# A change to a kernel

A Trainium2 kernel in Tile. Each change is traced through the code before it is run; then its result is given, and at the end why.

## The inputs

From the reference program:

~~~python
D_MODEL = 1024
BATCH = 1
SEQ = 512
DEPTH = 2
N_HEADS = 16
HEAD_DIM = D_MODEL // N_HEADS
D_FF = ((8 * D_MODEL // 3 + 127) // 128) * 128
CONV_WIDTH = 3
Q_BLOCK = 128
N_MIXERS = 2
N_MOD = 6
RMS_EPS = 1e-6
N_SB_LAYERS = (DEPTH + 1) // 2
N_FOX_LAYERS = DEPTH // 2
kernel_name = "hybrid_stickbreak_fox_convffn"
_drawn_inputs = setup_inputs
def setup_inputs(seed: int = 0) -> dict:
    key = jax.random.key(seed)
    ks = jax.random.split(key, 20)
    f32 = jnp.float32
    d, f, h = D_MODEL, D_FF, N_HEADS
    def nrm(k, shape, s):
        return jax.random.normal(k, shape, f32) * s
    return {
        "x": nrm(ks[0], (BATCH, SEQ, d), 1.0),
        "c": nrm(ks[1], (BATCH, d), 1.0),
        "w_mod": nrm(ks[2], (DEPTH, d, N_MOD * d), 0.5 * d ** -0.5),
        "b_mod": nrm(ks[3], (DEPTH, N_MOD * d), 0.02),
        "g_mix_pre": 1.0 + nrm(ks[4], (DEPTH, d), 0.05),
        "g_mix_post": 1.0 + nrm(ks[5], (DEPTH, d), 0.05),
        "w_qkv": nrm(ks[6], (DEPTH, d, 3 * d), d ** -0.5),
        "w_o": nrm(ks[7], (DEPTH, d, d), d ** -0.5),
        "w_fg": nrm(ks[8], (N_FOX_LAYERS, d, h), d ** -0.5),
        "b_fg": 3.0 + nrm(ks[9], (N_FOX_LAYERS, h), 0.5),
        "g_ffn_pre": 1.0 + nrm(ks[10], (DEPTH, d), 0.05),
        "g_ffn_post": 1.0 + nrm(ks[11], (DEPTH, d), 0.05),
        "w_ffn_gate": nrm(ks[12], (DEPTH, d, f), d ** -0.5),
        "w_ffn_up": nrm(ks[13], (DEPTH, d, f), d ** -0.5),
        "w_conv": nrm(ks[14], (DEPTH, CONV_WIDTH, f), CONV_WIDTH ** -0.5),
        "b_conv": nrm(ks[15], (DEPTH, f), 0.02),
        "w_ffn_down": nrm(ks[16], (DEPTH, f, d), f ** -0.5),
    }
def setup_inputs(seed=0):
    import zlib
    import numpy as np
    out = dict(_drawn_inputs(seed))
    spreads = {}
    factors = {'g_ffn_post': 2.927, 'b_conv': 7.668}
    for name, (base, spread) in spreads.items():
        noise = np.random.default_rng([zlib.crc32(name.encode()), seed]).standard_normal(out[name].shape)
        drawn = base * np.exp(spread * noise) if base else spread * noise
        out[name] = __import__('jax').numpy.asarray(drawn.astype(out[name].dtype))
    for name, factor in factors.items():
        out[name] = (out[name] * factor).astype(out[name].dtype)
    return out
~~~

## The kernel

This version passes the check below.

~~~python
from contextlib import ExitStack
import concourse.bass as bass
import concourse.tile as tile
from concourse import mybir
from concourse.masks import make_identity
from concourse._compat import with_exitstack
F32 = mybir.dt.float32
F32R = mybir.dt.float32r
BF16 = mybir.dt.bfloat16
AF = mybir.ActivationFunctionType
ALU = mybir.AluOpType
AX = mybir.AxisListType
P = 128
D = 1024
S = 512
NT = S // P
ND = D // P
NH = 16
HD = 64
NPAIR = NH // 2
F = 2816
NF = F // P
DEPTH = 2
EPS = 1e-6
BIG = 1e30
NS = 44
RES = 4
UNITS = [12] * 10 + [11] * 4 + [8, 7, 7]
SH_A, SC_A, GT_A, SH_F, SC_F, GT_F = range(6)
@with_exitstack
def trunk(ctx, tc, x, c, w_mod, b_mod, g_mix_pre, g_mix_post, w_qkv, w_o, w_fg, b_fg,
          g_ffn_pre, g_ffn_post, w_gate, w_up, w_conv, b_conv, w_down, out):
    nc = tc.nc
    cst = ctx.enter_context(tc.tile_pool(name="cst", bufs=1))
    sb = ctx.enter_context(tc.tile_pool(name="sb", bufs=1))
    pp = ctx.enter_context(tc.tile_pool(name="pp", bufs=8, space=bass.MemoryType.PSUM))
    dr = ctx.enter_context(tc.tile_pool(name="dr", bufs=1, space=bass.MemoryType.DRAM))
    serial = [0]
    def nm(s):
        serial[0] += 1
        return f"{s}_{serial[0]}"
    def bank(s="b"):
        return pp.tile([P, 512], F32, tag="bank", name=nm(s), bufs=8)
    def slot(s, dt=F32R):
        return sb.tile([P, 512], dt, tag="slot", name=nm(s), bufs=NS)
    def t2(s):
        return sb.tile([P, 512], F32, tag="t2", name=nm(s), bufs=4)
    def t4(s, dt=F32):
        return sb.tile([P, D], dt, tag="t4", name=nm(s), bufs=3)
    def tiny(s, n=1):
        return sb.tile([P, n], F32, tag=f"tiny{n}", name=nm(s), bufs=24)
    def junk():
        return sb.tile([P, 512], BF16, tag="junk", name=nm("junk"), bufs=1)
    idn = cst.tile([P, P], F32, name="idn")
    make_identity(nc, idn)
    idb = cst.tile([P, P], BF16, name="idb")
    nc.vector.tensor_copy(idb, idn)
    onesf = cst.tile([P, P], F32, name="onesf")
    nc.vector.memset(onesf, 1.0)
    ones = cst.tile([P, P], F32R, name="ones")
    nc.vector.tensor_copy(ones, onesf)
    mhalf = cst.tile([P, 1], F32, name="mhalf")
    nc.vector.memset(mhalf, -0.5)
    masks = []
    for name, fill, op in (("mask_strict", -BIG, ALU.is_gt), ("mask_causal", BIG, ALU.is_ge)):
        m = cst.tile([P, P], BF16, name=name)
        nc.vector.memset(m, 0.0)
        nc.gpsimd.affine_select(m, m, pattern=[[-1, P]], compare_op=op, fill=fill, base=0, channel_multiplier=1)
        masks.append(m)
    colA = cst.tile([P, P], F32, name="colA")
    colB = [cst.tile([P, 96], F32, name=f"colB{l}") for l in range(DEPTH)]
    rowsA = t2("rowsA")
    rowsB = t2("rowsB")
    nc.sync.dma_start(rowsB[88:96, :P], c.rearrange("b (r p) -> (b r) p", p=P))
    for l in range(DEPTH):
        nc.sync.dma_start(rowsA[64 * l : 64 * l + 48, :P], b_mod[l].rearrange("(r p) -> r p", p=P))
        nc.sync.dma_start(rowsA[64 * l + 48 : 64 * l + 56, :P], g_mix_pre[l].rearrange("(r p) -> r p", p=P))
        nc.sync.dma_start(rowsA[64 * l + 56 : 64 * l + 64, :P], g_ffn_pre[l].rearrange("(r p) -> r p", p=P))
        nc.sync.dma_start(rowsB[0:66, P * l : P * l + P], w_conv[l].rearrange("k (r p) -> (k r) p", p=P))
        nc.sync.dma_start(rowsB[66:88, P * l : P * l + P], b_conv[l].rearrange("(r p) -> r p", p=P))
    xs = cst.tile([P, NT, D], F32, name="xs")
    for t in range(NT):
        nc.sync.dma_start(xs[:, t, :], x[0, t * P : (t + 1) * P, :])
    ps = bank("pcol")
    nc.tensor.transpose(ps[:, :96], rowsB[:96, :P], idn[:96, :96])
    nc.vector.tensor_copy(colB[0], ps[:, :96])
    csil = cst.tile([P, ND], F32, name="csil")
    nc.scalar.activation(csil, colB[0][:, 88:96], AF.Sigmoid)
    nc.vector.tensor_tensor(csil, csil, colB[0][:, 88:96], op=ALU.mult)
    nc.tensor.transpose(ps[:, 128:256], rowsA[:, :P], idn)
    nc.vector.tensor_copy(colA, ps[:, 128:256])
    nc.tensor.transpose(ps[:, 256:344], rowsB[:88, P : 2 * P], idn[:88, :88])
    nc.vector.tensor_copy(colB[1][:, :88], ps[:, 256:344])
    made = {}
    def mod_part(l, comp):
        row = comp in (GT_A, GT_F)
        acc = sb.tile([P, D], F32, tag="acc", name=nm("acc"), bufs=1)
        lo_c = comp * D
        if row:
            nc.gpsimd.memset(acc, 0.0)
            nc.sync.dma_start(acc[0:1, :], b_mod[l : l + 1, lo_c : lo_c + D])
        for d in range(ND):
            w = t4("wm")
            nc.sync.dma_start(w, w_mod[l, d * P : (d + 1) * P, lo_c : lo_c + D])
            if d == 0 and not row:
                nc.vector.tensor_scalar(acc, w, csil[:, 0:1], None, op0=ALU.mult)
            else:
                nc.vector.scalar_tensor_tensor(acc, w, csil[:, d : d + 1], acc, op0=ALU.mult, op1=ALU.add)
            yield
        ah = t4("ah", F32R)
        nc.scalar.copy(ah, acc)
        al = t4("al", F32R)
        nc.vector.tensor_tensor(al, acc, ah.bitcast(F32), op=ALU.subtract)
        if row:
            res = sb.tile([P, D], F32, tag="gt", name=nm("gt"), bufs=2)
            gp = t4("gp")
            g = (g_mix_post if comp == GT_A else g_ffn_post)[l]
            nc.sync.dma_start(gp, g.rearrange("(o n) -> o n", o=1).to_broadcast([P, D]))
        else:
            res = cst.tile([P, ND], F32, name=nm("mc"))
        yield
        for h in range(2):
            cs = slice(512 * h, 512 * h + 512)
            ps = bank("pm")
            nc.tensor.matmul(ps, ones, ah[:, cs], start=True, stop=False)
            nc.tensor.matmul(ps, ones, al[:, cs], start=False, stop=True)
            if row:
                nc.vector.tensor_tensor(res[:, cs], ps, gp[:, cs], op=ALU.mult)
            else:
                t = t2("dg")
                nc.vector.tensor_tensor(t.rearrange("p (b k) -> p b k", b=4), ps.rearrange("p (b k) -> p b k", b=4),
                                        idn.unsqueeze(1).to_broadcast([P, 4, P]), op=ALU.mult)
                nc.vector.tensor_reduce(res[:, 4 * h : 4 * h + 4], t.rearrange("p (b k) -> p b k", b=4), axis=AX.X, op=ALU.add)
            yield
        if not row:
            nc.vector.tensor_tensor(res, res, colA[:, 64 * l + 8 * comp : 64 * l + 8 * comp + 8], op=ALU.add)
            if comp in (SC_A, SC_F):
                g0 = 64 * l + (48 if comp == SC_A else 56)
                nc.vector.scalar_tensor_tensor(res, res, 1.0, colA[:, g0 : g0 + 8], op0=ALU.add, op1=ALU.mult)
        made[l, comp] = res
    class Background:
        def __init__(self, parts):
            self.gens = [mod_part(*p) for p in parts]
        def step(self, n=1):
            while n and self.gens:
                try:
                    next(self.gens[0])
                    n -= 1
                except StopIteration:
                    self.gens.pop(0)
        def finish(self):
            while self.gens:
                self.step()
    def split(hi, lo, src):
        nc.scalar.copy(hi, src)
        nc.vector.tensor_tensor(lo, src, hi.bitcast(F32), op=ALU.subtract)
    def raw(src, inner):
        w = sb.tile([P, 1024], F32, tag="wf", name=nm("wf"), bufs=3)
        v = w.rearrange("p (a b) -> p a b", b=inner)
        nc.sync.dma_start(v, src)
        return w
    def w_tile(src, inner):
        w = raw(src, inner)
        hi = sb.tile([P, 1024], F32R, tag="wh", name=nm("wh"), bufs=3)
        lo = sb.tile([P, 1024], F32R, tag="wl", name=nm("wl"), bufs=3)
        split(hi, lo, w)
        return hi, lo
    def w_slots(src, inner):
        w = raw(src, inner)
        res = []
        for h in range(2):
            hi, lo = slot("sh"), slot("sl")
            split(hi, lo, w[:, 512 * h : 512 * h + 512])
            res.append((hi, lo))
        return res
    class Stream:
        def __init__(self):
            self.keys, self.fns, self.got, self.at = [], [], {}, 0
        def add(self, key, fn):
            self.keys.append(key)
            self.fns.append(fn)
        def upto(self, i):
            while self.at <= min(i, len(self.keys) - 1):
                self.got[self.keys[self.at]] = self.fns[self.at]()
                self.at += 1
        def need(self, key, ahead=2):
            i = self.keys.index(key)
            self.upto(i + ahead)
            return self.got[key]
    ws = Stream()
    for l in range(DEPTH):
        wq = w_qkv[l].rearrange("(d p) e -> p d e", p=P)
        for p in range(NPAIR):
            vs = [((l, "v", p // 2, i), wq[:, 4 * i : 4 * i + 4, 2 * D + p * P : 2 * D + p * P + 256], 256) for i in range(2) if p % 2 == 0]
            qks = [((l, "qk", p, j), wq[:, :, j * D + p * P : j * D + p * P + P], P) for j in range(2)]
            for key, src, inner in (vs + qks if p == 0 else qks + vs):
                ws.add(key, lambda src=src, inner=inner: w_tile(src, inner))
        for p in range(NPAIR):
            fn = w_tile if p < 3 else w_slots
            ws.add((l, "o", p), lambda fn=fn, l=l, p=p: fn(w_o[l, p * P : (p + 1) * P, :].unsqueeze(1), D))
        for f in range(NF):
            for j, w in enumerate((w_gate, w_up)):
                ws.add((l, "gu", f, j), lambda w=w, l=l, f=f: w_tile(
                    w[l].rearrange("(d p) e -> p d e", p=P)[:, :, f * P : (f + 1) * P], P))
        for f in range(NF):
            fn = w_tile if f < NF - RES else w_slots
            ws.add((l, "dn", f), lambda fn=fn, l=l, f=f: fn(w_down[l, f * P : (f + 1) * P, :].unsqueeze(1), D))
    def halves(w):
        if isinstance(w, tuple):
            return [(w[0][:, 512 * h : 512 * h + 512], w[1][:, 512 * h : 512 * h + 512]) for h in range(2)]
        return w
    def mm3(ps, lhs, rhs, first, last):
        (ah, al), (bh, bl) = lhs, rhs
        nc.tensor.matmul(ps, ah, bh, start=first, stop=False)
        nc.tensor.matmul(ps, ah, bl, start=False, stop=False)
        nc.tensor.matmul(ps, al, bh, start=False, stop=last)
    def rstd(parts):
        v = tiny("v")
        if len(parts) == 2:
            nc.vector.scalar_tensor_tensor(v, parts[0], EPS, parts[1], op0=ALU.add, op1=ALU.add)
        else:
            nc.vector.tensor_scalar(v, parts[0], EPS, None, op0=ALU.add)
        r = tiny("r")
        nc.gpsimd.tensor_tensor(r, v, mhalf, op=ALU.pow)
        return r
    def square(src):
        m = tiny("m")
        nc.scalar.activation(junk(), src, AF.Square, scale=1.0 / 32.0, accum_out=m)
        return m
    def new_ht():
        hi = sb.tile([P, ND, S], F32R, tag="hth", name=nm("hth"), bufs=1)
        lo = sb.tile([P, ND, S], F32R, tag="htl", name=nm("htl"), bufs=1)
        return hi, lo
    def block(ht, d, c0, c1):
        return ht[0][:, d, c0:c1], ht[1][:, d, c0:c1]
    def scaled(t):
        r = rstd([square(xs[:, t, 512 * h : 512 * h + 512]) for h in range(2)])
        xn = sb.tile([P, D], F32, tag="xn", name=nm("xn"), bufs=2)
        for h in range(2):
            nc.vector.tensor_scalar(xn[:, 512 * h : 512 * h + 512], xs[:, t, 512 * h : 512 * h + 512], r, None, op0=ALU.mult)
        return xn
    def modulated(t, xn, ht, gcol, shcol):
        ts_ = slice(t * P, (t + 1) * P)
        for h in range(2):
            ps = bank("pt")
            for j in range(4):
                d = 4 * h + j
                nc.tensor.transpose(ps[:, j * P : (j + 1) * P], xn[:, d * P : (d + 1) * P], idn)
            hf = t2("hf")
            for j in range(4):
                d = 4 * h + j
                js = slice(j * P, (j + 1) * P)
                nc.scalar.activation(hf[:, js], ps[:, js], AF.Identity, scale=gcol[:, d : d + 1], bias=shcol[:, d : d + 1])
            hi, lo = (x_[:, 4 * h : 4 * h + 4, ts_] for x_ in ht)
            hf = hf.rearrange("p (b k) -> p b k", b=4)
            nc.vector.tensor_copy(hi, hf)
            nc.vector.tensor_tensor(lo, hf, hi.bitcast(F32), op=ALU.subtract)
    def postnorm(t, banks, gt):
        r = rstd([square(b) for b in banks])
        for h in range(2):
            cs = slice(512 * h, 512 * h + 512)
            u = t2("u")
            nc.vector.scalar_tensor_tensor(u, banks[h], r, gt[:, cs], op0=ALU.mult, op1=ALU.mult)
            nc.vector.tensor_tensor(xs[:, t, cs], xs[:, t, cs], u, op=ALU.add)
    def proj(l, p, j, ht, scale, res, parts=((0, S),)):
        wh, wl = ws.need((l, "qk", p, j))
        ps = bank("pqk")
        for c0, c1 in parts:
            for d in range(ND):
                ds_ = slice(d * P, (d + 1) * P)
                mm3(ps[:, c0:c1], (wh[:, ds_], wl[:, ds_]), block(ht, d, c0, c1), d == 0, d == ND - 1)
                if c1 - c0 == S or d % 2:
                    yield
        hi, lo = slot("qh"), slot("ql")
        if scale is None:
            split(hi, lo, ps)
        else:
            nc.scalar.activation(hi, ps, AF.Copy, scale=scale)
            nc.vector.scalar_tensor_tensor(lo, ps, scale, hi.bitcast(F32), op0=ALU.mult, op1=ALU.subtract)
        res[p, j] = (hi, lo)
    def scores(l, hd, qb, q, k):
        r = slice(HD * hd, HD * hd + HD)
        n = (qb + 1) * P
        qs = slice(qb * P, n)
        ps = bank("ps")
        nc.tensor.matmul(ps[:, :n], q[0][r, qs], k[0][r, :n], start=True, stop=False)
        nc.tensor.matmul(ps[:, :n], q[0][r, qs], k[1][r, :n], start=False, stop=False)
        nc.tensor.matmul(ps[:, qs], idb, masks[l % 2], start=False, stop=False)
        nc.tensor.matmul(ps[:, :n], q[1][r, qs], k[0][r, :n], start=False, stop=True)
        return ps, n
    def stick(ps, n):
        bt, om = slot("bt", F32), slot("om", F32)
        nc.scalar.activation(om[:, :n], ps[:, :n], AF.Sigmoid, scale=-1.0)
        nc.scalar.activation(bt[:, :n], ps[:, :n], AF.Sigmoid)
        nc.vector.tensor_tensor_scan(om[:, :n][:, ::-1], om[:, :n][:, ::-1], om[:, :n][:, ::-1], 1.0, op0=ALU.mult, op1=ALU.bypass)
        nc.vector.tensor_tensor(bt[:, : n - 1], bt[:, : n - 1], om[:, 1:n], op=ALU.mult)
        return bt
    def fox(ps, n, cum):
        t = slot("fx", F32)
        m, s, r = tiny("mx"), tiny("sm"), tiny("rc")
        nc.vector.tensor_tensor_reduce(t[:, :n], ps[:, :n], cum[:, :n], 1.0, BIG, op0=ALU.add, op1=ALU.min, accum_out=m)
        nc.scalar.activation(t[:, :n], t[:, :n], AF.Exp, scale=-1.0, bias=m, accum_out=s)
        nc.vector.reciprocal(r, s)
        nc.vector.tensor_scalar(t[:, :n], t[:, :n], r, None, op0=ALU.mult)
        return t
    def transposed(probs):
        res = {}
        for kb in range(NT):
            n = (NT - kb) * P
            ps = bank("pa")
            for qb in range(NT - 1, kb - 1, -1):
                nc.tensor.transpose(ps[:, (qb - kb) * P : (qb - kb + 1) * P], probs[qb][:, kb * P : (kb + 1) * P], idn)
            if kb == 1:
                shared = slot("ah"), slot("al")
            hi, lo = (slot("ah"), slot("al")) if kb in (0, 2) else shared
            o = 384 if kb == 3 else 0
            hi, lo = hi[:, o : o + n], lo[:, o : o + n]
            split(hi, lo, ps[:, :n])
            res[kb] = (hi, lo)
            yield res
    def weighted(hd, v, at, o):
        po = bank("po")
        for kb in range(NT):
            vs = slice(kb * P, (kb + 1) * P)
            mm3(po[:, kb * P :], (v[0][:, vs], v[1][:, vs]), at[kb], kb == 0, kb == NT - 1)
            yield
        r = slice(HD * hd, HD * hd + HD)
        split(o[0][r, :], o[1][r, :], po[r, :])
    def values(l, g, t, ht, vt):
        w = [ws.need((l, "v", g, i)) for i in range(2)]
        ps = bank("pv")
        ts_ = slice(t * P, (t + 1) * P)
        for d in range(ND):
            c = slice(256 * (d % 4), 256 * (d % 4) + 256)
            mm3(ps[:, :256], block(ht, d, t * P, (t + 1) * P), (w[d // 4][0][:, c], w[d // 4][1][:, c]), d == 0, d == ND - 1)
            if d % 2:
                yield
        for j in range(2):
            if 2 * g + j not in vt:
                vt[2 * g + j] = (slot("vh"), slot("vl"))
            hi, lo = vt[2 * g + j]
            split(hi[:, ts_], lo[:, ts_], ps[:, j * P : (j + 1) * P])
    def forget(ht):
        w = sb.tile([P, ND * NH], F32, tag="fgw", name="fgw", bufs=1)
        nc.sync.dma_start(w.rearrange("p (d h) -> p d h", h=NH), w_fg[0].rearrange("(d p) h -> p d h", p=P))
        bcol = cst.tile([NH, 1], F32, name="bfg")
        nc.sync.dma_start(bcol, b_fg[0].rearrange("(h o) -> h o", o=1))
        wh = sb.tile([P, ND * NH], F32R, tag="fgh", name="fgh", bufs=1)
        wl = sb.tile([P, ND * NH], F32R, tag="fgl", name="fgl", bufs=1)
        split(wh, wl, w)
        ps = bank("pf")
        for d in range(ND):
            s = slice(d * NH, (d + 1) * NH)
            mm3(ps[:NH, :], (wh[:, s], wl[:, s]), block(ht, d, 0, S), d == 0, d == ND - 1)
        f, a, e = t2("f"), t2("a"), t2("e")
        f, a, e = f[:NH, :], a[:NH, :], e[:NH, :]
        nc.vector.tensor_scalar(f, ps[:NH, :], bcol, None, op0=ALU.add)
        nc.vector.scalar_tensor_tensor(a, f, -1.0, f, op0=ALU.mult, op1=ALU.max)
        nc.scalar.activation(e, a, AF.Exp, scale=-1.0)
        nc.scalar.activation(a, e, AF.Ln, bias=1.0)
        nc.vector.scalar_tensor_tensor(f, f, 0.0, a, op0=ALU.min, op1=ALU.subtract)
        nc.vector.tensor_tensor_scan(e, f, f, 0.0, op0=ALU.add, op1=ALU.bypass)
        cd = dr.tile([NH, S], F32, name="cumd")
        nc.sync.dma_start(cd, e)
        def get(h):
            b = slot("cum", F32)
            nc.sync.dma_start(b, cd[h : h + 1, :].to_broadcast([P, S]))
            return b
        return get
    class Filler:
        def __init__(self, gens):
            self.gens = list(gens)
        def run(self, n):
            while n > 0 and self.gens:
                try:
                    next(self.gens[0])
                    n -= 1
                except StopIteration:
                    self.gens.pop(0)
        def finish(self):
            self.run(1 << 30)
    def chain(*gens):
        for g in gens:
            yield from g
    def drain(g):
        for _ in g:
            pass
    def attention(l, qk, vt, ot, filler, units, bg):
        get = cums_of.get(l)
        late = None
        for h in range(NH + 1):
            p, hd = divmod(h, 2)
            done = [0, 0]
            def fill(n=1):
                done[0] += n
                u = (units[h] * min(done[0], 12) + 11) // 12 - done[1]
                done[1] += u
                filler.run(u)
            if h < NH and hd == 0:
                cums = [get(2 * p), get(2 * p + 1)] if get else None
                ot.append((slot("oh"), slot("ol")))
            probs, at = {}, None
            turned = transposed(late[0]) if late else None
            for qb in range(NT - 1, -1, -1):
                if h < NH:
                    ps, n = scores(l, hd, qb, qk[p, 0], qk[p, 1])
                    probs[qb] = stick(ps, n) if l % 2 == 0 else fox(ps, n, cums[hd])
                    fill()
                if turned:
                    at = next(turned)
                    fill()
            fill(2)
            if late:
                drain(turned)
                for i, _ in enumerate(weighted(late[1] % 2, vt[late[1] // 2], at, ot[late[1] // 2])):
                    if i % 2:
                        fill()
            fill(12)
            late = (probs, h)
            bg.step(3)
    bg = Background([(0, SC_A), (0, SH_A)])
    bg.finish()
    ht = new_ht()
    for t in range(NT):
        xn = scaled(t)
        modulated(t, xn, ht, made[0, SC_A], made[0, SH_A])
    cums_of = {}
    ready = lambda: None
    for l in range(DEPTH):
        bg = Background([(l, GT_A), (l, SC_F), (l, SH_F), (l, GT_F)])
        scale = -0.125 if l % 2 else 0.125
        vt, qk = {}, {}
        for t in range(NT - 1):
            drain(values(l, 0, t, ht, vt))
        first = proj(l, 0, 0, ht, scale, qk, ((0, 256), (256, 512)))
        for _ in range(4):
            next(first)
        ready()
        drain(values(l, 0, NT - 1, ht, vt))
        drain(first)
        drain(proj(l, 0, 1, ht, None, qk))
        if l % 2:
            cums_of[l] = forget(ht)
        banks = {}
        def project(t, ps_):
            ts_ = slice(t * P, (t + 1) * P)
            if t not in banks:
                banks[t] = [bank("po"), bank("po")]
            for p in ps_:
                w = halves(ws.need((l, "o", p)))
                for h in range(2):
                    mm3(banks[t][h], (ot[p][0][:, ts_], ot[p][1][:, ts_]), w[h], p == 0, p == NPAIR - 1)
                    yield
        gens, ot = [], []
        for p in range(1, NPAIR):
            gens += [proj(l, p, 0, ht, scale, qk), proj(l, p, 1, ht, None, qk)]
            if p % 2 == 0:
                gens += [values(l, p // 2, t, ht, vt) for t in range(NT)]
        gens += [project(t, ps_) for ps_ in (range(3), range(3, 5)) for t in range(2)] + [project(2, range(3))]
        filler = Filler(gens)
        attention(l, qk, vt, ot, filler, UNITS, bg)
        filler.finish()
        bg.finish()
        ht = new_ht()
        xn = {}
        def finish_o(t, ps_):
            drain(project(t, ps_))
            postnorm(t, banks[t], made[l, GT_A])
            xn[t] = scaled(t)
        def finish_h(t):
            modulated(t, xn[t], ht, made[l, SC_F], made[l, SH_F])
        finish_o(0, range(5, NPAIR))
        drain(project(3, range(3)))
        finish_o(1, range(5, NPAIR))
        finish_o(2, range(3, NPAIR))
        finish_h(0)
        finish_o(3, range(3, NPAIR))
        finish_h(1)
        bg = Background([(l + 1, SC_A), (l + 1, SH_A)] if l + 1 < DEPTH else [])
        cb = colB[l]
        ys = []
        def gate_up(f, j, ps, c0, c1):
            wh, wl = ws.need((l, "gu", f, j))
            for d in range(ND):
                ds_ = slice(d * P, (d + 1) * P)
                mm3(ps[:, c0:c1], (wh[:, ds_], wl[:, ds_]), block(ht, d, c0, c1), d == 0, d == ND - 1)
        def conv_act(f, g, u):
            a = t2("cv")
            nc.scalar.activation(a, g, AF.Identity, scale=cb[:, 44 + f : 45 + f], bias=cb[:, 66 + f : 67 + f])
            nc.vector.scalar_tensor_tensor(a[:, 1:], g[:, :-1], cb[:, 22 + f : 23 + f], a[:, 1:], op0=ALU.mult, op1=ALU.add)
            nc.vector.scalar_tensor_tensor(a[:, 2:], g[:, :-2], cb[:, f : f + 1], a[:, 2:], op0=ALU.mult, op1=ALU.add)
            nc.scalar.activation(a, a, AF.Silu)
            nc.vector.tensor_tensor(a, a, u, op=ALU.mult)
            yh, yl = slot("yh"), slot("yl")
            split(yh, yl, a)
            ys.append((yh, yl))
        first = [(bank("pgu"), bank("pgu")) for _ in range(2)]
        gate_up(0, 0, first[0][0], 0, 256)
        gate_up(0, 1, first[0][1], 0, 256)
        finish_h(2)
        gate_up(1, 0, first[1][0], 0, 256)
        finish_h(3)
        gate_up(0, 0, first[0][0], 256, 512)
        gate_up(0, 1, first[0][1], 256, 512)
        conv_act(0, *first[0])
        gate_up(1, 0, first[1][0], 256, 512)
        gate_up(1, 1, first[1][1], 0, 512)
        conv_act(1, *first[1])
        for f in range(2, NF):
            g, u = bank("pgu"), bank("pgu")
            gate_up(f, 0, g, 0, 512)
            gate_up(f, 1, u, 0, 512)
            conv_act(f, g, u)
            bg.step(2)
        bg.finish()
        banks = [[bank("pd"), bank("pd")] for _ in range(NT)]
        def down(f, t):
            w = halves(ws.need((l, "dn", f)))
            ts_ = slice(t * P, (t + 1) * P)
            for h in range(2):
                mm3(banks[t][h], (ys[f][0][:, ts_], ys[f][1][:, ts_]), w[h], f == 0, f == NF - 1)
        for f in range(NF - RES):
            for t in range(NT):
                down(f, t)
        last = l + 1 == DEPTH
        if not last:
            ht = new_ht()
        def finish_next(t, l=l, xn=xn, ht=ht):
            if l + 1 < DEPTH:
                modulated(t, xn[t], ht, made[l + 1, SC_A], made[l + 1, SH_A])
        for t in range(NT):
            for f in range(NF - RES, NF):
                down(f, t)
            postnorm(t, banks[t], made[l, GT_F])
            if last:
                nc.sync.dma_start(out[0, t * P : (t + 1) * P, :], xs[:, t, :])
            else:
                xn[t] = scaled(t)
            if t:
                finish_next(t - 1)
        ready = lambda f=finish_next: f(NT - 1)
_INS = ["x", "c", "w_mod", "b_mod", "g_mix_pre", "g_mix_post", "w_qkv", "w_o", "w_fg", "b_fg",
        "g_ffn_pre", "g_ffn_post", "w_ffn_gate", "w_ffn_up", "w_conv", "b_conv", "w_ffn_down"]
_OUTS = [((1, S, D), "float32")]
def kernel(**inputs):
    import numpy as _np
    import concourse.bacc as _bacc
    import concourse.tile as _tile
    from concourse import mybir as _mybir
    from concourse.bass_utils import run_bass_kernel_spmd as _run
    nc = _bacc.Bacc("TRN2", target_bir_lowering=False, num_devices=1, dynamic_dma_scratch_size=1024)
    arrays, args = {}, []
    for name in _INS:
        a = _np.ascontiguousarray(inputs[name])
        arrays[f"in_{name}_dram"] = a
        args.append(nc.dram_tensor(f"in_{name}_dram", a.shape, _mybir.dt.from_np(a.dtype), kind="ExternalInput").ap())
    for i, (shape, dtype) in enumerate(_OUTS):
        dt = _mybir.dt.from_np(_np.dtype(dtype))
        args.append(nc.dram_tensor(f"out_{i}_dram", shape, dt, kind="ExternalOutput").ap())
    with _tile.TileContext(nc) as tc:
        with tc.manual_schedule(engines={_mybir.EngineType.PE, _mybir.EngineType.SP}):
            trunk(tc, *args)
    r = _run(nc, [arrays], core_ids=[0])
    return r.results[0]["out_0_dram"]
~~~

## The check

Each version is built for the chip and then run in the instruction-level simulator with its race detector on. The run must end, and the outputs must be finite and agree with the reference within bounds. A version can fail by a data race, a semaphore race, a deadlock, NaN or inf, wrong values, a read of memory that it has not written, or a refusal by the build. The simulator fills memory that was never written with NaN and refuses most reads of bytes that still belong to an earlier tile. Tile gives a tile its slot at its first write; tiles of one tag take their slots in the order in which the code first writes them, while other ready work may be reordered; a deadlock over slots is found when the kernel is built.

## Change 1, to the kernel above

~~~diff
--- before.py
+++ after.py
@@ -25,7 +25,7 @@
 BIG = 1e30
 NS = 44
 RES = 4
-UNITS = [12] * 10 + [11] * 4 + [8, 7, 7]
+UNITS = [[10] * 14 + [8, 7, 7], [12] * 10 + [11] * 4 + [8, 7, 7]]
 SH_A, SC_A, GT_A, SH_F, SC_F, GT_F = range(6)
 @with_exitstack
 def trunk(ctx, tc, x, c, w_mod, b_mod, g_mix_pre, g_mix_post, w_qkv, w_o, w_fg, b_fg,
@@ -49,8 +49,8 @@
         return sb.tile([P, D], dt, tag="t4", name=nm(s), bufs=3)
     def tiny(s, n=1):
         return sb.tile([P, n], F32, tag=f"tiny{n}", name=nm(s), bufs=24)
-    def junk():
-        return sb.tile([P, 512], BF16, tag="junk", name=nm("junk"), bufs=1)
+    def junk(n=512):
+        return sb.tile([P, n], BF16, tag=f"junk{n}", name=nm("junk"), bufs=1)
     idn = cst.tile([P, P], F32, name="idn")
     make_identity(nc, idn)
     idb = cst.tile([P, P], BF16, name="idb")
@@ -68,30 +68,37 @@
         nc.gpsimd.affine_select(m, m, pattern=[[-1, P]], compare_op=op, fill=fill, base=0, channel_multiplier=1)
         masks.append(m)
     colA = cst.tile([P, P], F32, name="colA")
-    colB = [cst.tile([P, 96], F32, name=f"colB{l}") for l in range(DEPTH)]
-    rowsA = t2("rowsA")
-    rowsB = t2("rowsB")
-    nc.sync.dma_start(rowsB[88:96, :P], c.rearrange("b (r p) -> (b r) p", p=P))
-    for l in range(DEPTH):
-        nc.sync.dma_start(rowsA[64 * l : 64 * l + 48, :P], b_mod[l].rearrange("(r p) -> r p", p=P))
-        nc.sync.dma_start(rowsA[64 * l + 48 : 64 * l + 56, :P], g_mix_pre[l].rearrange("(r p) -> r p", p=P))
-        nc.sync.dma_start(rowsA[64 * l + 56 : 64 * l + 64, :P], g_ffn_pre[l].rearrange("(r p) -> r p", p=P))
-        nc.sync.dma_start(rowsB[0:66, P * l : P * l + P], w_conv[l].rearrange("k (r p) -> (k r) p", p=P))
-        nc.sync.dma_start(rowsB[66:88, P * l : P * l + P], b_conv[l].rearrange("(r p) -> r p", p=P))
+    colB = [cst.tile([P, 88], F32, name=f"colB{l}") for l in range(DEPTH)]
     xs = cst.tile([P, NT, D], F32, name="xs")
-    for t in range(NT):
-        nc.sync.dma_start(xs[:, t, :], x[0, t * P : (t + 1) * P, :])
-    ps = bank("pcol")
-    nc.tensor.transpose(ps[:, :96], rowsB[:96, :P], idn[:96, :96])
-    nc.vector.tensor_copy(colB[0], ps[:, :96])
     csil = cst.tile([P, ND], F32, name="csil")
-    nc.scalar.activation(csil, colB[0][:, 88:96], AF.Sigmoid)
-    nc.vector.tensor_tensor(csil, csil, colB[0][:, 88:96], op=ALU.mult)
-    nc.tensor.transpose(ps[:, 128:256], rowsA[:, :P], idn)
-    nc.vector.tensor_copy(colA, ps[:, 128:256])
-    nc.tensor.transpose(ps[:, 256:344], rowsB[:88, P : 2 * P], idn[:88, :88])
-    nc.vector.tensor_copy(colB[1][:, :88], ps[:, 256:344])
+    rowsA, rowsB, rowsC = t2("rowsA"), t2("rowsB"), t2("rowsC")
+    nc.sync.dma_start(rowsC[:ND, :P], c.rearrange("b (r p) -> (b r) p", p=P))
+    nc.scalar.dma_start(rowsA[:96, :P], b_mod.rearrange("l (r p) -> (l r) p", p=P))
+    nc.scalar.dma_start(rowsA[96:112, :P], g_mix_pre.rearrange("l (r p) -> (l r) p", p=P))
+    nc.scalar.dma_start(rowsA[112:, :P], g_ffn_pre.rearrange("l (r p) -> (l r) p", p=P))
+    def b_col(l, comp):
+        return colA[:, 48 * l + 8 * comp : 48 * l + 8 * comp + 8]
+    def g_col(l, comp):
+        o = (96 if comp == SC_A else 112) + 8 * l
+        return colA[:, o : o + 8]
+    def mod_columns():
+        ps = bank("pcol")
+        nc.tensor.transpose(ps[:, :ND], rowsC[:ND, :P], idn[:ND, :ND])
+        nc.scalar.activation(csil, ps[:, :ND], AF.Sigmoid)
+        nc.vector.tensor_tensor(csil, csil, ps[:, :ND], op=ALU.mult)
+        nc.tensor.transpose(ps[:, 128:256], rowsA[:, :P], idn)
+        nc.scalar.copy(colA, ps[:, 128:256])
+    def conv_columns():
+        for l in range(DEPTH):
+            nc.sync.dma_start(rowsB[0:66, P * l : P * l + P], w_conv[l].rearrange("k (r p) -> (k r) p", p=P))
+            nc.sync.dma_start(rowsB[66:88, P * l : P * l + P], b_conv[l].rearrange("(r p) -> r p", p=P))
+        ps = bank("pcol")
+        for l in range(DEPTH):
+            nc.tensor.transpose(ps[:, P * l : P * l + 88], rowsB[:88, P * l : P * l + P], idn[:88, :88])
+            nc.vector.tensor_copy(colB[l], ps[:, P * l : P * l + 88])
     made = {}
+    def diagonal(dst, src):
+        nc.vector.tensor_tensor_reduce(junk(P), src, idn, 1.0, 0.0, op0=ALU.mult, op1=ALU.add, accum_out=dst)
     def mod_part(l, comp):
         row = comp in (GT_A, GT_F)
         acc = sb.tile([P, D], F32, tag="acc", name=nm("acc"), bufs=1)
@@ -127,16 +134,13 @@
             if row:
                 nc.vector.tensor_tensor(res[:, cs], ps, gp[:, cs], op=ALU.mult)
             else:
-                t = t2("dg")
-                nc.vector.tensor_tensor(t.rearrange("p (b k) -> p b k", b=4), ps.rearrange("p (b k) -> p b k", b=4),
-                                        idn.unsqueeze(1).to_broadcast([P, 4, P]), op=ALU.mult)
-                nc.vector.tensor_reduce(res[:, 4 * h : 4 * h + 4], t.rearrange("p (b k) -> p b k", b=4), axis=AX.X, op=ALU.add)
+                for j in range(4):
+                    diagonal(res[:, 4 * h + j : 4 * h + j + 1], ps[:, j * P : (j + 1) * P])
             yield
         if not row:
-            nc.vector.tensor_tensor(res, res, colA[:, 64 * l + 8 * comp : 64 * l + 8 * comp + 8], op=ALU.add)
+            nc.vector.tensor_tensor(res, res, b_col(l, comp), op=ALU.add)
             if comp in (SC_A, SC_F):
-                g0 = 64 * l + (48 if comp == SC_A else 56)
-                nc.vector.scalar_tensor_tensor(res, res, 1.0, colA[:, g0 : g0 + 8], op0=ALU.add, op1=ALU.mult)
+                nc.vector.scalar_tensor_tensor(res, res, 1.0, g_col(l, comp), op0=ALU.add, op1=ALU.mult)
         made[l, comp] = res
     class Background:
         def __init__(self, parts):
@@ -193,7 +197,10 @@
         for p in range(NPAIR):
             vs = [((l, "v", p // 2, i), wq[:, 4 * i : 4 * i + 4, 2 * D + p * P : 2 * D + p * P + 256], 256) for i in range(2) if p % 2 == 0]
             qks = [((l, "qk", p, j), wq[:, :, j * D + p * P : j * D + p * P + P], P) for j in range(2)]
-            for key, src, inner in (vs + qks if p == 0 else qks + vs):
+            order = vs + qks if p == 0 else qks + vs
+            if l == 0:
+                order = ([], qks[1:], qks)[p] if p < 3 else order
+            for key, src, inner in order:
                 ws.add(key, lambda src=src, inner=inner: w_tile(src, inner))
         for p in range(NPAIR):
             fn = w_tile if p < 3 else w_slots
@@ -233,19 +240,24 @@
         return hi, lo
     def block(ht, d, c0, c1):
         return ht[0][:, d, c0:c1], ht[1][:, d, c0:c1]
-    def scaled(t):
-        r = rstd([square(xs[:, t, 512 * h : 512 * h + 512]) for h in range(2)])
-        xn = sb.tile([P, D], F32, tag="xn", name=nm("xn"), bufs=2)
+    def stats(t):
+        return rstd([square(xs[:, t, 512 * h : 512 * h + 512]) for h in range(2)])
+    def scaled(t, r=None, out=None):
+        if r is None:
+            r = stats(t)
+        if out is None:
+            out = sb.tile([P, D], F32, tag="xn", name=nm("xn"), bufs=2)
+            out = [out[:, 512 * h : 512 * h + 512] for h in range(2)]
         for h in range(2):
-            nc.vector.tensor_scalar(xn[:, 512 * h : 512 * h + 512], xs[:, t, 512 * h : 512 * h + 512], r, None, op0=ALU.mult)
-        return xn
+            nc.vector.tensor_scalar(out[h], xs[:, t, 512 * h : 512 * h + 512], r, None, op0=ALU.mult)
+        return out
     def modulated(t, xn, ht, gcol, shcol):
         ts_ = slice(t * P, (t + 1) * P)
         for h in range(2):
             ps = bank("pt")
             for j in range(4):
                 d = 4 * h + j
-                nc.tensor.transpose(ps[:, j * P : (j + 1) * P], xn[:, d * P : (d + 1) * P], idn)
+                nc.tensor.transpose(ps[:, j * P : (j + 1) * P], xn[h][:, j * P : (j + 1) * P], idn)
             hf = t2("hf")
             for j in range(4):
                 d = 4 * h + j
@@ -271,13 +283,15 @@
                 mm3(ps[:, c0:c1], (wh[:, ds_], wl[:, ds_]), block(ht, d, c0, c1), d == 0, d == ND - 1)
                 if c1 - c0 == S or d % 2:
                     yield
+        res[p, j] = scaled_split(ps, scale)
+    def scaled_split(ps, scale):
         hi, lo = slot("qh"), slot("ql")
         if scale is None:
             split(hi, lo, ps)
         else:
             nc.scalar.activation(hi, ps, AF.Copy, scale=scale)
             nc.vector.scalar_tensor_tensor(lo, ps, scale, hi.bitcast(F32), op0=ALU.mult, op1=ALU.subtract)
-        res[p, j] = (hi, lo)
+        return hi, lo
     def scores(l, hd, qb, q, k):
         r = slice(HD * hd, HD * hd + HD)
         n = (qb + 1) * P
@@ -329,17 +343,18 @@
     def values(l, g, t, ht, vt):
         w = [ws.need((l, "v", g, i)) for i in range(2)]
         ps = bank("pv")
-        ts_ = slice(t * P, (t + 1) * P)
         for d in range(ND):
             c = slice(256 * (d % 4), 256 * (d % 4) + 256)
             mm3(ps[:, :256], block(ht, d, t * P, (t + 1) * P), (w[d // 4][0][:, c], w[d // 4][1][:, c]), d == 0, d == ND - 1)
             if d % 2:
                 yield
-        for j in range(2):
-            if 2 * g + j not in vt:
-                vt[2 * g + j] = (slot("vh"), slot("vl"))
-            hi, lo = vt[2 * g + j]
-            split(hi[:, ts_], lo[:, ts_], ps[:, j * P : (j + 1) * P])
+        keep_values(ps, range(2 * g, 2 * g + 2), t, vt)
+    def keep_values(ps, pairs, t, vt):
+        for j, p in enumerate(pairs):
+            if p not in vt:
+                vt[p] = (slot("vh"), slot("vl"))
+            hi, lo = vt[p]
+            split(hi[:, t * P : (t + 1) * P], lo[:, t * P : (t + 1) * P], ps[:, j * P : (j + 1) * P])
     def forget(ht):
         w = sb.tile([P, ND * NH], F32, tag="fgw", name="fgw", bufs=1)
         nc.sync.dma_start(w.rearrange("p (d h) -> p d h", h=NH), w_fg[0].rearrange("(d p) h -> p d h", p=P))
@@ -417,28 +432,169 @@
                         fill()
             fill(12)
             late = (probs, h)
-            bg.step(3)
-    bg = Background([(0, SC_A), (0, SH_A)])
-    bg.finish()
-    ht = new_ht()
-    for t in range(NT):
-        xn = scaled(t)
-        modulated(t, xn, ht, made[0, SC_A], made[0, SH_A])
+            bg.step(3 if h > 1 else 0)
+    def begin(vt, qk):
+        ht = new_ht()
+        w0 = w_mod[0].rearrange("(d p) (c j e) -> p d c j e", p=P, c=6, j=ND)
+        def load(j):
+            res = []
+            for i in range(2):
+                w = t4("wm") if i else sb.tile([P, D], F32, tag="xn", name=nm("wm"), bufs=2)
+                v = w.rearrange("p (d c e) -> p d c e", d=4, c=2)
+                for k in range(2):
+                    nc.sync.dma_start(v[:, :, k, :], w0[:, 4 * i : 4 * i + 4, (SH_A, SC_A)[k], j, :])
+                res.append(v)
+            return res
+        def weights(j):
+            w = sb.tile([P, 1024], F32, tag="wf", name=nm("wf"), bufs=3)
+            rows = w_qkv[0, j * P : (j + 1) * P, :]
+            nc.sync.dma_start(w[:, 0:512], rows[:, 2 * D : 2 * D + 512])
+            nc.sync.dma_start(w[:, 512:768], rows[:, 0:256])
+            nc.sync.dma_start(w[:, 768:896], rows[:, D : D + P])
+            return w
+        def parted(w):
+            hi = sb.tile([P, 1024], F32R, tag="wh", name=nm("wh"), bufs=3)
+            lo = sb.tile([P, 1024], F32R, tag="wl", name=nm("wl"), bufs=3)
+            nc.scalar.copy(hi[:, :896], w[:, :896])
+            nc.gpsimd.tensor_tensor(lo[:, :896], w[:, :896], hi[:, :896].bitcast(F32), op=ALU.subtract)
+            return hi, lo
+        g1 = cst.tile([P, ND], F32, name="g1")
+        cols = cst.tile([P, 4 * ND], F32, name="cols0")
+        part, xt, acc = {}, [], []
+        def gather(j, ds_):
+            if 0 in ds_:
+                part[j] = [slot("acc0", F32)[:, : 2 * P], slot("acc0h")[:, : 2 * P], slot("acc0l")[:, : 2 * P]]
+            for d in ds_:
+                src = w[j][d // 4][:, d % 4].rearrange("p c e -> p (c e)")
+                if d == 0:
+                    nc.vector.tensor_scalar(part[j][0], src, csil[:, 0:1], None, op0=ALU.mult)
+                else:
+                    nc.vector.scalar_tensor_tensor(part[j][0], src, csil[:, d : d + 1], part[j][0], op0=ALU.mult, op1=ALU.add)
+        def narrow(j):
+            f, hi, lo = part[j]
+            split(hi, lo, f)
+        def total(j):
+            _, hi, lo = part[j]
+            part[j].append(bank("pm"))
+            ps = part[j][3][:, : 2 * P]
+            nc.tensor.matmul(ps, ones, hi, start=True, stop=False)
+            nc.tensor.matmul(ps, ones, lo, start=False, stop=True)
+        def columns(j):
+            ps = part[j][3]
+            m = cols[:, 4 * j : 4 * j + 4]
+            for k in range(2):
+                diagonal(m[:, k : k + 1], ps[:, k * P : (k + 1) * P])
+            nc.vector.tensor_scalar(m[:, 2:3], m[:, 0:1], b_col(0, SH_A)[:, j : j + 1], None, op0=ALU.add)
+            nc.vector.tensor_scalar(m[:, 3:4], m[:, 1:2], g1[:, j : j + 1], g_col(0, SC_A)[:, j : j + 1], op0=ALU.add, op1=ALU.mult)
+        def modulate(j):
+            hf = t2("hf")
+            m = cols[:, 4 * j : 4 * j + 4]
+            nc.scalar.activation(hf, xt[j], AF.Identity, scale=m[:, 3:4], bias=m[:, 2:3])
+            hi, lo = block(ht, j, 0, S)
+            nc.scalar.copy(hi, hf)
+            return lo, hf, hi
+        def rest(lo, hf, hi):
+            nc.gpsimd.tensor_tensor(lo, hf, hi.bitcast(F32), op=ALU.subtract)
+        def multiply(j, i):
+            hi, lo = wq[j]
+            if i < NT:
+                mm3(acc[i], block(ht, j, i * P, (i + 1) * P), (hi[:, :512], lo[:, :512]), j == 0, j == ND - 1)
+            else:
+                c = slice(512 + P * (i - NT), 512 + P * (i - NT + 1))
+                mm3(acc[i], (hi[:, c], lo[:, c]), block(ht, j, 0, S), j == 0, j == ND - 1)
+        def turn(t):
+            for d in range(ND):
+                if t == 0:
+                    xt.append(bank("pt"))
+                nc.tensor.transpose(xt[d][:, t * P : (t + 1) * P], xn[t][d // 4][:, (d % 4) * P : (d % 4 + 1) * P], idn)
+        def settle(d):
+            ps, xt[d] = xt[d], slot("xt", F32)
+            nc.scalar.copy(xt[d], ps)
+        w, wq = {0: load(0)}, {}
+        mod_columns()
+        for t in range(NT):
+            nc.sync.dma_start(xs[:, t, :], x[0, t * P : (t + 1) * P, :])
+        wraw = {0: weights(0)}
+        w[1] = load(1)
+        wraw[1] = weights(1)
+        w[2] = load(2)
+        xn = []
+        gather(0, range(ND))
+        r = stats(0)
+        narrow(0)
+        total(0)
+        nc.vector.tensor_scalar(g1, b_col(0, SC_A), 1.0, None, op0=ALU.add)
+        for t in range(NT):
+            xn.append(scaled(t, r, [slot("xn", F32), slot("xn", F32)]))
+            if t + 1 < NT:
+                r = stats(t + 1)
+            if t == 0:
+                columns(0)
+            turn(t)
+        wq[0] = parted(wraw[0])
+        settle(0)
+        m = modulate(0)
+        gather(1, range(0, 6))
+        rest(*m)
+        gather(1, range(6, ND))
+        for d in range(1, 5):
+            settle(d)
+        narrow(1)
+        wq[1] = parted(wraw[1])
+        for d in range(5, ND):
+            settle(d)
+        acc += [bank("pv") for _ in range(7)]
+        for j in range(ND):
+            n = j + 1
+            order, lead = ((4, 6, 0, 1, 2, 3, 5), 2) if j == ND - 1 else (range(7), 2 if j else 3)
+            for i in order[:lead]:
+                multiply(j, i)
+            if n < ND:
+                if n + 1 < ND:
+                    gather(n + 1, range(0, 2))
+                if n > 1:
+                    narrow(n)
+                total(n)
+                if n + 1 < ND:
+                    gather(n + 1, range(2, 3))
+                columns(n)
+                m = modulate(n)
+                if n + 1 < ND:
+                    gather(n + 1, range(3, 6))
+                rest(*m)
+                if n + 1 < ND:
+                    gather(n + 1, range(6, ND))
+                    wraw[n + 1] = weights(n + 1)
+                    wq[n + 1] = parted(wraw[n + 1])
+                if n + 2 < ND:
+                    w[n + 2] = load(n + 2)
+            for i in order[lead:]:
+                multiply(j, i)
+        qk[0, 0] = scaled_split(acc[4], 0.125)
+        qk[0, 1] = scaled_split(acc[6], None)
+        for t in range(NT):
+            keep_values(acc[t], range(4), t, vt)
+        qk[1, 0] = scaled_split(acc[5], 0.125)
+        return ht
     cums_of = {}
-    ready = lambda: None
     for l in range(DEPTH):
         bg = Background([(l, GT_A), (l, SC_F), (l, SH_F), (l, GT_F)])
         scale = -0.125 if l % 2 else 0.125
         vt, qk = {}, {}
-        for t in range(NT - 1):
-            drain(values(l, 0, t, ht, vt))
-        first = proj(l, 0, 0, ht, scale, qk, ((0, 256), (256, 512)))
-        for _ in range(4):
-            next(first)
-        ready()
-        drain(values(l, 0, NT - 1, ht, vt))
-        drain(first)
-        drain(proj(l, 0, 1, ht, None, qk))
+        if l == 0:
+            with tc.manual_schedule(engines={mybir.EngineType.Activation, mybir.EngineType.DVE, mybir.EngineType.Pool}):
+                ht = begin(vt, qk)
+            conv_columns()
+        else:
+            for t in range(NT - 1):
+                drain(values(l, 0, t, ht, vt))
+            first = proj(l, 0, 0, ht, scale, qk, ((0, 256), (256, 512)))
+            for _ in range(4):
+                next(first)
+            ready()
+            drain(values(l, 0, NT - 1, ht, vt))
+            drain(first)
+            drain(proj(l, 0, 1, ht, None, qk))
         if l % 2:
             cums_of[l] = forget(ht)
         banks = {}
@@ -453,12 +609,13 @@
                     yield
         gens, ot = [], []
         for p in range(1, NPAIR):
-            gens += [proj(l, p, 0, ht, scale, qk), proj(l, p, 1, ht, None, qk)]
-            if p % 2 == 0:
+            gens += [proj(l, p, j, ht, s, qk) for j, s in ((0, scale), (1, None)) if (p, j) not in qk]
+            if p % 2 == 0 and p not in vt:
                 gens += [values(l, p // 2, t, ht, vt) for t in range(NT)]
         gens += [project(t, ps_) for ps_ in (range(3), range(3, 5)) for t in range(2)] + [project(2, range(3))]
         filler = Filler(gens)
-        attention(l, qk, vt, ot, filler, UNITS, bg)
+        with tc.manual_schedule(engines={mybir.EngineType.Activation, mybir.EngineType.DVE}):
+            attention(l, qk, vt, ot, filler, UNITS[l], bg)
         filler.finish()
         bg.finish()
         ht = new_ht()
~~~

### Trace

1. Hunks in order.
 - `UNITS` becomes a list per layer; layer 0 gets `[10] * 14 + [8, 7, 7]`.
 - `junk(n)` has tag `junk{n}`; `junk128` is new, 256 bytes per partition.
 - `rowsA`, `rowsB`, `rowsC` share tag `t2` (4 slots); `mod_columns`/`conv_columns` take tag `bank`.
 - `diagonal` replaces multiply plus reduce; `b_col`/`g_col` re-index `colA`.
 - The weight stream of layer 0 loses keys for pairs 0 to 3.
 - `stats`/`scaled`/`modulated` pass halves as lists; `scaled_split` and `keep_values` are factored out.
 - `begin` is new: tags `xn`, `t4`, `wf`, `wh`, `wl`, `slot`, `bank`, `t2` and others, with ACT, DVE and Pool manually ordered.
 - `attention` of both layers now runs under `manual_schedule(engines={Activation, DVE})`.

2. Column indices. `colA` row r of `rowsA`: b_mod at 48*l + 8*comp, g_mix_pre at 96 + 8*l, g_ffn_pre at 112 + 8*l. `b_col` and `g_col` use these numbers. `rowsA[:96]`, `[96:112]` and `[112:]` cover 128 rows, so the transpose reads only written bytes. `rowsC[:8]` is transposed with `idn[:8, :8]`. `colB` of 88 columns holds 66 + 22. This closes.

3. `diagonal`: PSUM source, SBUF `idn`, one PSUM tensor input, bf16 SBUF output. The Trainium skill's PSUM page allows a VectorE read with one tensor input from PSUM. Pool work in `begin` (`rest`, `parted`, the `pow` in `rstd`) touches only SBUF. Legal.

4. Banks in `begin`. `pcol` and `pm` of `total(0)` come first, then eight `xt` banks in `turn(0)`. `columns(0)` is emitted before `turn(0)` and frees `pm`; the `colA` copy frees `pcol`. `settle(0..7)` copies each `xt` bank to a slot. Then 3 `acc` banks, `pm` of j = 1, and 4 more `acc`: 8 in all. For j = 2, `columns(1)` frees `pm` before `total(2)`. It fits.

5. Slots in `begin`: 8 `xn`, 8 `xt`, 3 per gathered j, later 8 for v and 6 for q/k, against 44. `load(2)` reuses `load(0)`'s `xn` slot after `gather(0)`. `parted` for j = 3 reuses the slot of `wq[0]`, whose `multiply(0, i)` are all emitted by then. No cycle appears.

6. Values. `acc[0..3]` are 512 wide, giving v pairs 0 to 3; `acc[4]`, `acc[5]` are q of pairs 0, 1 and `acc[6]` is k of pair 0 (weights columns 768:896). Hence `qk` lacks (1,1), which the stream order `([], qks[1:], qks)[p]` supplies first. For p = 2, `p not in vt` is false, matching the absent v keys.

7. Filler units, layer 0. Pair 1 takes 8, pair 2 16, pair 3 16, pair 4 16 plus 16 for values, pair 5 16, pair 6 16 plus 16, pair 7 16: 136. Projections: 12 + 8 + 6 = 26. Sum 162 = 140 + 22. Pair 7 is needed at h = 14, with 140 units run, above 136. Pair 6 needs 104 of 120, pair 5 88 of 100. All are in time.

8. Does ACT order in `attention` agree with the weight slots? `proj` calls `ws.need(key)`, which runs `upto(i + 2)`: three tiles of `wh`, bufs=3, and the third takes the slot of the one whose matmuls are all already emitted. That is harmless. `values` differs: `w = [ws.need((l, "v", g, i)) for i in range(2)]`. Around pair 4 the keys run qk(4,0), qk(4,1), v(2,0), v(2,1), qk(5,0), qk(5,1). The need for v(2,0) reaches qk(5,0); the need for v(2,1) reaches qk(5,1). Live then are v(2,0), v(2,1) and qk(5,0), three slots. The `split` of qk(5,1), `nc.scalar.copy(hi, src)`, is a fourth tile and must have the slot of v(2,0). That slot is released only after the last reader, `values(0, 2, 3)` at d = 3.

9. Where does this copy fall? Values of t = 0 start at unit 57. Head 5 covers units 51 to 60; with 10 units, `(10*k + 11)//12` gives 7 at k = 8, so the copy enters ACT's order at the last fill of the qb loop of head 5. Values t = 0 occupy units 57-60, t = 1 61-64, t = 2 65-68, and t = 3 with d = 2, 3 is unit 70, at k = 11 of head 6.

10. What must PE issue before unit 70? In head 6: four score blocks, four `transposed` groups of head 5, and `weighted` of head 5 up to its second yield. `weighted` reads `at[kb]`, whose `split` begins with `nc.scalar.copy`, placed on ACT after the copy of step 8. With ACT kept in written order, that split waits for the copy, the copy waits for the v(2,0) slot, and the slot waits for a matmul that PE has behind `weighted`. This is a cycle.

11. Would it dissolve if the inner `manual_schedule` set PE free? Tiles of tag `bank` are first written in code order. Between the `pv` of t = 0 and the `pv` of t = 3 come the `po` of head 4, the `pv` of t = 1 and 2, four `ps` and four `pa`: more than eight, none of which is freed without an ACT instruction behind the blocked copy (`stick` reads `ps` on ACT, `split` reads `pa` and `po`). So t = 3 cannot obtain its bank either way. The cycle stands.

12. Did the old code have it? The same fourth tile was asked for, but ACT and DVE were not in the manual set (`PE, SP` only), so other ready ACT work could pass the waiting copy. The hunk wrapping `attention` removes that freedom.

13. Remaining places. `bg.step(3 if h > 1 else 0)` leaves 45 steps; `bg.finish()` takes any rest. `conv_columns` runs before `colB` is first read in `conv_act`. `modulated` takes halves from `scaled` everywhere, `xn[t]` included. Nothing earlier fails.

14. Forecast: the numbers and indices of the new prologue hold together. The in-order ACT in `attention` meets a weight prefetch that needs a slot held by matmuls later in the order, so a slot deadlock is expected, found when the kernel is built. The residual doubt is how strictly the manual schedule holds ACT to written order, which the printed lines do not show.

Verdict before the run: it deadlocks (chance of passing: 22 in 100).

### Result

The version deadlocked.

~~~text
DeadlockException: Deadlock detected!
Tile wh_370_1560 (needed by I-1562, InstTensorCopy from kernel.py::159) is waiting for a slot of tag 'wh' of pool 'sb' (bufs=3); all of that tag's slots are held by wh_307_1323, wh_332_1419, wh_367_1554.
Tile wm_411_1787 (needed by I-1788, InstDMACopy from kernel.py::111) is waiting for a slot of tag 't4' of pool 'sb' (bufs=3); all of that tag's slots are held by gp_341_1456, wm_377_1613, wm_410_1784.
Tile pa_394_1676 (needed by I-1677, InstMatmult from kernel.py::326) is waiting for a slot of tag 'bank' of pool 'pp' (bufs=8); all of that tag's slots are held by pa_388_1644, pm_374_1604, pm_375_1608, po_373_1583, ps_380_1618, ps_391_1659, pv_372_1564, pv_387_1637.
If the tiles on a line above must be live at the same time, raise bufs= for their tag or give some of them another tag.
  line 717, in kernel: with _tile.TileContext(nc) as tc:
~~~

## Trying a fix

Steps 8 to 10 found it: `wh_370_1560` is the fourth tile, qk(5,1), behind v(2,0), v(2,1) and qk(5,0), likely `wh_307_1323`, `wh_332_1419` and `wh_367_1554`. The second v key must prefetch one tile less; `attention` can then keep its written order.

~~~diff
--- before.py
+++ after.py
@@ -342,5 +342,5 @@
         split(o[0][r, :], o[1][r, :], po[r, :])
     def values(l, g, t, ht, vt):
-        w = [ws.need((l, "v", g, i)) for i in range(2)]
+        w = [ws.need((l, "v", g, i), 2 - i) for i in range(2)]
         ps = bank("pv")
         for d in range(ND):
~~~

Both v keys now stop at qk(5,0), three live `wh` and `wl` tiles; `proj(5, 0)` asks for the next two after every values matmul is written. Group 3 and groups 1 to 3 of layer 1 gain the same order, and no space is added. The remaining risk is the `slot` tag at heads 14 and 15, where prefetched `o` weights bring the count to about 44 and PE must run ahead to free the q/k tiles. Chance of passing: 77 in 100.

The patched version passed the check.

The patched version passed, with `attention` still under its inner `manual_schedule`; it was not run on a chip. The one-line patch cures the fault and keeps the whole change. It gives up only the earlier prefetch of the tile after v(g,1)'s next key, in both layers. The forecast's `slot` count of about 44, and its claim that PE must run ahead there, are neither confirmed nor refuted by the pass.

## Why change 1 failed

The deciding rule is that, with `bufs=3` and three tiles awaiting readers, a fourth request stops an engine held to written order until a slot is freed. Here the last reader that frees one comes, on PE, after work that needs ACT instructions written behind the blocked copy, so the stop is a deadlock and not only a wait. It comes from the stated check and the message. The first passing kernel made the same fourth request, but there only PE and SP were ordered, so ready ACT work could pass.

On a chip. The build stops while the instructions are being ordered, so no program exists and nothing reaches a chip.

The trace in hindsight. Steps 8 to 11 decided it, with the right tile, slot holders and order. Recounted: unit 57 falls at k = 8 of head 5, since (80 + 11)//12 = 7, and unit 70 at k = 11 of head 6, since 121//12 = 10. Step 11 left out the two `pm` banks that the message lists among the eight; its own eleven banks already exceed eight. Step 14's doubt, how strictly ACT keeps written order, is answered by the deadlock, and the patched version shows that the written order itself can stay. The effect of the inner schedule on PE, left open in step 11, is not settled.

To carry over. When a change fixes an engine's order by hand, count for each prefetch on that engine the tiles of its tag still awaiting a later reader. A copy that needs one slot more than `bufs` holds back everything behind it on that engine. It deadlocks when the reader that would free the slot depends on something held back, and otherwise it only waits.
